# A change to a kernel

A Trainium2 kernel in Tile. Each change is traced through the code before it is run; then its result is given, and at the end why.

## The inputs

From the reference program:

~~~python
D_MODEL = 1024
BATCH = 1
SEQ = 512
DEPTH = 2
MEM_LEN = 256
MIX_WIDTH = D_MODEL
A_WIDTH = MIX_WIDTH // 2
HGRN_HEAD_DIM = 128
HGRN_HEADS = A_WIDTH // HGRN_HEAD_DIM
HGRN_CHUNK = 64
B_WIDTH = MIX_WIDTH - A_WIDTH
CONV_WIDTH = 31
C_WIDTH = MIX_WIDTH // 2
MOBA_HEAD_DIM = 64
MOBA_HEADS = C_WIDTH // MOBA_HEAD_DIM
MOBA_BLOCK = 256
MOBA_TOPK = 3
MOBA_QCHUNK = 64
D_WIDTH = MIX_WIDTH - C_WIDTH
SGU_CHUNK = 128
SGU_GROUPS = 4
SGU_GROUP_DIM = D_WIDTH // SGU_GROUPS
XA_HEADS = 4
XA_HEAD_DIM = D_MODEL // XA_HEADS
FFN_HIDDEN = ((-(-8 * D_MODEL // 3) + 255) // 256) * 256
EVEN_IN = 4 * A_WIDTH + 2 * B_WIDTH
ODD_IN = 3 * C_WIDTH + 2 * D_WIDTH
N_EVEN = (DEPTH + 1) // 2
N_ODD = DEPTH // 2
EPS = 1e-6
kernel_name = 'hybrid_hgrn2_conv_moba_sgu_trunk'
_first_inputs = setup_inputs
_narrow_inputs = setup_inputs
~~~

The reference program's inputs, by name, type and shape:

~~~text
x: float32 [1, 512, 1024]
mem: float32 [1, 256, 1024]
norm_mix: float32 [2, 1024]
norm_xattn: float32 [2, 1024]
norm_ffn: float32 [2, 1024]
mem_norm: float32 [1024]
final_norm: float32 [1024]
w_in_ab: float32 [1, 1024, 3072]
w_out_ab: float32 [1, 1024, 1024]
hgrn_lower_bounds: float32 [3, 512]
hgrn_out_norm: float32 [1, 512]
conv_dw_w: float32 [1, 31, 512]
conv_dw_b: float32 [1, 512]
conv_ln_g: float32 [1, 512]
conv_ln_b: float32 [1, 512]
w_in_cd: float32 [1, 1024, 2560]
w_out_cd: float32 [1, 1024, 1024]
sgu_ln_g: float32 [1, 512]
sgu_ln_b: float32 [1, 512]
sgu_w: float32 [1, 4, 128, 128]
sgu_b: float32 [1, 4, 128]
xa_wq: float32 [2, 1024, 1024]
xa_wkv: float32 [2, 1024, 2048]
xa_wo: float32 [2, 1024, 1024]
ffn_w_in: float32 [2, 1024, 5632]
ffn_w_out: float32 [2, 2816, 1024]
~~~

## The kernel

This version passes the check below. Parts that the changes do not touch are left out, as marked.

~~~python
from contextlib import ExitStack, nullcontext
import concourse.bass as bass
import concourse.tile as tile
from concourse import mybir
from concourse.masks import make_identity
from concourse._compat import with_exitstack
F32 = mybir.dt.float32
F32R = mybir.dt.float32r
I32 = mybir.dt.int32
AF = mybir.ActivationFunctionType
ALU = mybir.AluOpType
AX = mybir.AxisListType
P = 128
D = 1024
KT = D // P
T = 512
NT = T // P
MEM = 256
NM = MEM // P
FH = 2816
COLUMNS, _at = {}, 0
for _name, _n in (("norm_mix", 16), ("norm_xattn", 16), ("norm_ffn", 16), ("mem_norm", 8), ("final_norm", 8),
                  ("hgrn_out_norm", 4), ("conv_dw_b", 4), ("conv_ln_g", 4), ("conv_ln_b", 4), ("sgu_ln_g", 4),
                  ("sgu_ln_b", 4), ("conv_dw_w", 124)):
    COLUMNS[_name] = _at
    _at += _n
EPS = 1e-6
NEG = -3.0e38
SLOTS = 90
RAW_AHEAD = 8
SPLIT_AHEAD = 4
SPLIT_AHEAD_S = 6
SUM_AHEAD = 3
RAW_LIVE = 20
WARM = 2
POOL_CONV = 2
POOL_TAP = 1.8
DVE_TAP = 1.0
Z_LAG = 4
MOBA_S = 1.3
MOBA_T = 1.75
MOBA_LAG = 4
MOBA_AHEAD = 2
HGRN_LAG = 0
XA_Q = 1.5
XA_PV = 2.5
MOBA_O = 0.5
MOBA_PV = 3
SUM_LAG = 5.5
A_CONV = -100
A_Z = -50
A_HGRN = 100
A_MEM = -100
A_NORM = 100
class Inert:
    def __getattr__(self, name):
        return self
    def __call__(self, *args, **kwargs):
        return self
    def __getitem__(self, key):
        return self
class _Joined:
    def __init__(self, a, b):
        self.a, self.b = a, b
    def __len__(self):
        return len(self.a) + len(self.b)
    def __getitem__(self, k):
        if isinstance(k, slice):
            return (self.a + self.b)[k]
        return self.a[k] if k < len(self.a) else self.b[k - len(self.a)]
    def __iter__(self):
        return iter(self.a + self.b)
    def __contains__(self, x):
        return x in self.a or x in self.b
class Trunk:
    def __init__(self, ctx, tc, a, out, units=None):
        self.a, self.out = a, out
        self.dry = units is None
        self.units = [] if self.dry else units
        self.loads, self.raw, self.parts, self.kept = [], {}, [], {}
        self.split_at, self.load_at, self.sum_at, self.live = 0, 0, 0, 0
        self.n, self.streams, self.now, self.n_strassen = 0, [], 0.0, 0
        self.moba_done = 0
        if self.dry:
            self.nc = self.const = self.resid = self.big = self.small = Inert()
            self.psum = self.nc
            return
        self.tc, self.nc = tc, tc.nc
        pool = lambda name, bufs, **k: ctx.enter_context(tc.tile_pool(name=name, bufs=bufs, **k))
        self.const = pool("const", 1)
        self.resid = pool("resid", 1)
        self.big = pool("big", SLOTS)
        self.small = pool("small", 8)
        self.psum = pool("psum", 8, space=bass.MemoryType.PSUM)
    def uid(self, s):
        self.n += 1
        return f"{s}_{self.n}"
    def t(self, s, dt=F32):
        return self.big.tile([P, T], dt, tag="b", name=self.uid(s))
    def pair(self, s):
        return self.t(s + "h", F32R), self.t(s + "l", F32R)
    def ps(self, s):
        return self.psum.tile([P, 512], F32, tag="p", name=self.uid(s))
    def sm(self, s, n, dt=F32):
        return self.small.tile([P, n], dt, tag=f"s{n}", name=self.uid(s))
    def ahead(self, n):
        return nullcontext() if self.dry or not n else self.tc.high_priority(offset=n)
    def weave(self, stream, wait=0, ahead=0):
        self.streams.append([stream, self.now + wait, ahead])
    def tick(self, us):
        self.now += us
        for s in list(self.streams):
            if s[1] <= self.now:
                try:
                    with self.ahead(s[2]):
                        s[1] = self.now + (next(s[0]) or 0)
                except StopIteration:
                    self.streams.remove(s)
    def until(self, done):
        while not done():
            self.tick(0.5)
    def mm3(self, out, lhs, rhs, start, stop):
        seq = ((lhs[0], rhs[0]), (lhs[0], rhs[1]), (lhs[1], rhs[0]))
        for i, (w, x) in enumerate(seq):
            self.nc.tensor.matmul(out, lhsT=w, rhs=x, start=start and i == 0, stop=stop and i == 2,
                                  skip_group_check=True)
    def mm(self, out, lhs, rhs, start=True, stop=True):
        self.nc.tensor.matmul(out, lhsT=lhs, rhs=rhs, start=start, stop=stop, skip_group_check=True)
    def transpose(self, out, src):
        self.nc.tensor.transpose(out, src, self.ident)
    def his(self, *splits):
        for src, (hi, lo) in splits:
            self.nc.scalar.activation(hi, src, AF.Copy)
    def los(self, *splits):
        for src, (hi, lo) in splits:
            self.nc.vector.tensor_sub(lo, src, hi.bitcast(F32))
    def gain_his(self, *splits):
        for src, g, (hi, lo) in splits:
            self.nc.scalar.activation(hi, src, AF.Copy, scale=g)
    def gain_los(self, *splits):
        for src, g, (hi, lo) in splits:
            self.nc.vector.scalar_tensor_tensor(lo, src, g, hi.bitcast(F32), op0=ALU.mult, op1=ALU.subtract)
    def loads_of(self, i):
        item = self.units[i]
        if item[0] == "p":
            return [(i, item[1:])]
        _, unit, q, j, w, ca, cb, width = item
        names = {1: ("11",), 2: ("21",), 6: ("12", "22")}.get(q, ())
        return [((unit, n, j), (w, 2 * j + (n[0] == "2"), 1, cb if n[1] == "2" else ca, width)) for n in names]
    def load_units(self, ahead):
        while self.load_at < len(self.loads) and self.live < ahead:
            key, (w, k0, nk, c0, ncol) = self.loads[self.load_at]
            self.load_at += 1
            self.live += 1
            raw = self.t("wr")
            self.nc.sync.dma_start(raw[:, :nk * ncol].rearrange("p (k c) -> p k c", k=nk),
                                   w[k0 * P:(k0 + nk) * P, c0:c0 + ncol].rearrange("(k p) c -> p k c", p=P))
            self.raw[key] = raw
    def sums(self, i):
        item = self.units[i]
        if item[0] == "p":
            return
        _, unit, q, j, _, _, _, n = item
        nc, at = self.nc, lambda name: self.raw[unit, name, j][:, :n]
        if q in (6, 4):
            self.finish_of(self.raw[unit, "11" if q == 6 else "21", j])
        if q == 6:
            nc.vector.tensor_add(at("11"), at("11"), at("12"))
            self.raw[unit, "6", j] = self.t("w6")
            nc.vector.tensor_add(at("6"), at("11"), at("22"))
        if q == 7:
            nc.gpsimd.tensor_add(at("12"), at("12"), at("22"))
        if q == 4:
            nc.vector.tensor_add(at("21"), at("21"), at("6"))
    def sum_ahead(self, n):
        while self.sum_at < min(n, len(self.units)):
            self.load_for(self.sum_at)
            self.sums(self.sum_at)
            self.sum_at += 1
    def source(self, i):
        item = self.units[i]
        if item[0] == "p":
            self.live -= 1
            return self.raw.pop(i), item[3] * item[5]
        _, unit, q, j, _, _, _, n = item
        at = lambda name: self.raw[unit, name, j]
        if q == 6:
            return at("6"), n
        last = {5: "11", 7: "12", 4: "21", 3: "22"}.get(q)
        if last:
            self.live -= 1
            return self.raw.pop((unit, last, j)), n
        return at({1: "11", 2: "21"}[q]), n
    def first_loads(self, n):
        if not self.dry:
            if not self.loads:
                self.loads = [x for i in range(len(self.units)) for x in self.loads_of(i)]
            self.load_units(n)
    def load_for(self, i):
        while any(key not in self.raw for key, _ in self.loads_of(i)):
            self.load_units(self.live + 1)
    def split_next(self):
        item = self.units[self.split_at]
        self.load_for(self.split_at)
        self.sum_ahead(self.split_at + 1)
        raw, n = self.source(self.split_at)
        self.split_at += 1
        hi, lo = self.pair("w")
        self.his((raw[:, :n], (hi[:, :n], lo[:, :n])))
        self.parts.append([item, hi, lo, raw, n])
    def block(self, item):
        if self.dry:
            self.units.append(item)
            return self.nc, self.nc
        if not self.loads:
            self.loads = [x for i in range(len(self.units)) for x in self.loads_of(i)]
        s = item[0] == "s"
        self.load_units(RAW_LIVE if s else RAW_AHEAD)
        while not self.parts:
            self.split_next()
            self.finish_split()
        got, hi, lo, raw, n = self.parts.pop(0)
        if raw is not None:
            self.los((raw[:, :n], (hi[:, :n], lo[:, :n])))
        assert got[2 if s else 2:] == item[2:], (got, item)
        while self.split_at < len(self.units) and len(self.parts) < (SPLIT_AHEAD_S if s else SPLIT_AHEAD):
            self.split_next()
        if s and self.units[min(self.split_at + SUM_AHEAD, len(self.units) - 1)][0] == "s":
            self.sum_ahead(self.split_at + SUM_AHEAD)
        self.load_units(RAW_LIVE if s else RAW_AHEAD)
        return hi, lo
    def finish_of(self, raw):
        for part in self.parts:
            item, hi, lo, r, n = part
            if r is raw:
                self.los((r[:, :n], (hi[:, :n], lo[:, :n])))
                part[3] = None
    def unit(self, w, k0, nk, c0, ncol):
        hi, lo = self.block(("p", w, k0, nk, c0, ncol))
        shape = lambda x: x if self.dry else x[:, :nk * ncol].rearrange("p (k c) -> p k c", k=nk)
        return shape(hi), shape(lo)
    def finish_split(self):
        for part in self.parts:
            item, hi, lo, raw, n = part
            if raw is not None:
                self.los((raw[:, :n], (hi[:, :n], lo[:, :n])))
                part[3] = None
                return
    def proj_t(self, w, c0, acts, n=T, k0=0, order=None, accs=None, stop=True, size=2):
        begin = accs is None
        if begin:
            accs = [self.ps("pt") for _ in range(2)]
        groups = []
        for k in order or range(len(acts)):
            if groups and len(groups[-1]) < size and groups[-1][-1] == k - 1:
                groups[-1].append(k)
            else:
                groups.append([k])
        for gi, g in enumerate(groups):
            hi, lo = self.unit(w, k0 + g[0], len(g), c0, 256)
            for m in range(2):
                for i, k in enumerate(g):
                    s = slice(m * P, (m + 1) * P)
                    self.mm3(accs[m][:, :n], (hi[:, i, s], lo[:, i, s]), acts[k],
                             start=begin and gi == 0 and i == 0,
                             stop=stop and gi == len(groups) - 1 and i == len(g) - 1)
                    self.finish_split()
                    self.tick(3 * n / 2400)
        return accs
    def proj_tok(self, w, c0, acts, nt=NT):
        accs = [self.ps("pk") for _ in range(nt)]
        for k, (xh, xl) in enumerate(acts):
            hi, lo = self.unit(w, k, 1, c0, 512)
            for t in range(nt):
                s = slice(t * P, (t + 1) * P)
                self.mm3(accs[t], (xh[:, s], xl[:, s]), (hi[:, 0], lo[:, 0]), start=k == 0, stop=k == len(acts) - 1)
                self.finish_split()
                self.tick(0.65)
        return accs
# ... lines 280 to 296 left out
            for p in range(2):
                done(q, p, banks[home, p])
    def constants(self):
        nc, a, c = self.nc, self.a, self.const
        self.zeros = self.t("zeros")
        nc.vector.memset(self.zeros, 0.0)
        self.ident = c.tile([P, P], F32, name="ident")
        if not self.dry:
            make_identity(nc, self.ident)
        def ones(name, v, n):
            o = c.tile([P, n], F32, name=name)
            nc.vector.memset(o, v)
            return o
        self.o1024 = ones("o1024", 1.0 / 1024, 1)
        self.o512 = ones("o512", 1.0 / 512, P)
        self.o128 = ones("o128", 1.0 / 128, 1)
        self.mhalf = ones("mhalf", -0.5, 4)
        cols = a["columns"]
        self.cols = c.tile([P, cols.shape[1]], F32, name="cols")
        nc.scalar.dma_start(self.cols, cols)
        self.cw = self.cols[:, COLUMNS["conv_dw_w"]:]
    def vcol(self, name, k):
        i = COLUMNS[name] + k
        return self.cols[:, i:i + 1]
    def masks(self):
        g, c = self.nc.gpsimd, self.const
        self.tri = c.tile([P, 4, P], F32, name="tri")
        g.memset(self.tri, 1.0)
        g.affine_select(out=self.tri, in_=self.tri, compare_op=ALU.is_ge, fill=0.0, base=0,
                        pattern=[[0, 4], [1, P]], channel_multiplier=-1)
        g.memset(self.tri[0:64, :, 64:128], 0.0)
        self.rev = c.tile([P, P], F32, name="rev")
        g.memset(self.rev, 1.0)
        g.affine_select(out=self.rev, in_=self.rev, compare_op=ALU.is_ge, fill=0.0, base=-1,
                        pattern=[[-1, P]], channel_multiplier=1)
        g.memset(self.rev[64:128, 0:64], 0.0)
        self.causal = c.tile([P, T], F32, name="causal")
        g.memset(self.causal, 0.0)
        g.affine_select(out=self.causal, in_=self.causal, compare_op=ALU.is_ge, fill=NEG, base=T - P,
                        pattern=[[-1, T]], channel_multiplier=1)
    def lower_bound(self):
        nc = self.nc
        hb = [self.t("hb") for _ in range(3)]
        for i in range(3):
            nc.sync.dma_start(hb[i], self.a["hgrn_lower_bounds"][0 + i].partition_broadcast(P))
        m = self.t("hm")
        yield 12
        nc.vector.tensor_max(m, hb[0], hb[1])
        nc.vector.tensor_max(m, m, hb[2])
        for i in range(3):
            nc.vector.tensor_sub(hb[i], hb[i], m)
        yield 3
        for i in range(3):
            nc.scalar.activation(hb[i], hb[i], AF.Exp)
        yield 3
        nc.vector.tensor_add(m, hb[0], hb[1])
        nc.vector.tensor_add(m, m, hb[2])
        yield 1
        for i in range(4):
            s = slice(i * P, (i + 1) * P)
            nc.vector.reciprocal(m[:, s], m[:, s])
            yield 1
        nc.vector.tensor_mul(hb[0], hb[0], m)
        nc.vector.tensor_scalar(hb[1], hb[0], -1.0, 1.0, op0=ALU.mult, op1=ALU.add)
        self.lb, self.oml = hb[0], hb[1]
    def tok_rstd(self, ms, n, s):
        e, r = self.sm(s + "e", 4), self.sm(s + "r", 4)
        self.nc.vector.tensor_scalar(e[:, :n], ms, EPS, None, op0=ALU.add)
        self.nc.gpsimd.tensor_tensor(r[:, :n], e[:, :n], self.mhalf[:, :n], op=ALU.pow)
        return r
    def spread(self, r, n=NT):
        ps = self.ps("spread")
        for t in range(n):
            self.transpose(ps[:, t * P:(t + 1) * P], r[:, t:t + 1].to_broadcast([P, P]))
        return ps
    def colsum_tok(self, srcs, ones, n=NT):
        ps = self.ps("cst")
        for i, src in enumerate(srcs):
            for t in range(n):
                self.mm(ps[:, t:t + 1], src[:, t * P:(t + 1) * P], ones[:, :1], start=i == 0 and t == 0,
                        stop=i == len(srcs) - 1)
        return ps
    def square(self, k):
        nc = self.nc
        if self.ssum is None:
            self.ssum = self.t("ssum")
            nc.scalar.activation(self.ssum, self.x[k], AF.Square)
        else:
            sq = self.t("sq")
            nc.scalar.activation(sq, self.x[k], AF.Square)
            nc.gpsimd.tensor_add(self.ssum, self.ssum, sq)
    def new_x(self):
        self.xg, self.ssum = [None] * KT, None
        self.xc = [None] * 4
    def x_norm(self, every=True):
        self.r = self.rb = None
        yield SUM_LAG
        r = self.tok_rstd(self.colsum_tok([self.ssum], self.o1024)[:, :NT], NT, "xn")
        if every:
            yield 2
            ps = self.spread(r)
            rb = self.t("rb")
            self.nc.vector.tensor_copy(rb, ps)
            self.rb = rb
        self.r = r
    def load_x(self):
        nc = self.nc
        self.xpair = [self.resid.tile([P, 2, T], F32, name=f"x{k}", tag=f"x{k}") for k in range(KT // 2)]
# ... lines 405 to 415 left out
        for k in range(0, KT, 2):
            parts = []
            for i in (k, k + 1):
                self.xg[i] = self.pair("xg")
                parts.append((self.x[i], self.vcol("norm_mix", i), self.xg[i]))
            self.gain_his(*parts)
            self.gain_los(*parts)
        def squares():
            for k in range(KT):
                self.square(k)
                yield 1.2
            self.weave(self.x_norm(), 2.5, A_NORM)
# ... lines 428 to 430 left out
    def out_proj(self, w, acts, g, order=None, k0=0, partial=False, late=None):
# ... lines 432 to 435 left out
        def done(mp, accs):
# ... lines 437 to 445 left out
            elif g is not None:
                parts = []
                for k in pairs:
                    self.xg[k] = self.pair("xg")
                    parts.append((self.x[k], self.vcol(g[0], g[1] * KT + k), self.xg[k]))
                self.gain_his(*parts)
# ... lines 452 to 470 left out
    def combine(self, mp, g):
        nc = self.nc
        a, b = slice(0, T // 2), slice(T // 2, T)
        g0, g1, c = self.t("g0"), self.t("g1"), self.t("c56")
        for i, f in enumerate((g0, g1)):
            k = 2 * mp + i
            nc.scalar.activation(f, self.x[k], AF.Copy, scale=self.vcol(g[0], g[1] * KT + k))
        if mp % 2 == 0:
            self.c3 = self.t("c3"), self.pair("a3")
        c3, p3 = self.c3
        h = b if mp % 2 else a
        nc.vector.tensor_sub(c[:, a], g0[:, b], g1[:, b])
        nc.vector.tensor_sub(g0[:, b], g0[:, a], g0[:, b])
        nc.gpsimd.tensor_sub(c[:, b], c[:, a], g0[:, a])
        nc.gpsimd.tensor_add(c3[:, h], g1[:, a], c[:, b])
        pairs = [self.pair("xc") for _ in range(3)]
        splits = list(zip((g0, g1, c), pairs)) + [(c3[:, h], tuple(x[:, h] for x in p3))]
        self.his(*splits)
        self.los(*splits)
        part = lambda pr, s: tuple(x[:, s] for x in pr)
        self.xc[mp] = {1: part(pairs[0], a), 7: part(pairs[0], b), 2: part(pairs[1], a), 4: part(pairs[1], b),
                       5: part(pairs[2], a), 6: part(pairs[2], b), 3: part(p3, h)}
    def mem_prep(self):
        nc = self.nc
        self.mem = None
        mt = [self.t("mem") for _ in range(KT // 2)]
        halves = [slice(i * MEM, (i + 1) * MEM) for i in range(2)]
        for kp in range(KT // 2):
            nc.scalar.dma_start(mt[kp].rearrange("p (k m) -> p k m", k=2),
                                self.a["mem"][2 * kp * P:(2 * kp + 2) * P, :].rearrange("(k p) m -> p k m", p=P))
        yield 6
        sqs = [self.t("msq") for _ in range(KT // 2)]
        for kp in range(KT // 2):
            nc.scalar.activation(sqs[kp], mt[kp], AF.Square)
            if kp:
                nc.gpsimd.tensor_add(sqs[0], sqs[0], sqs[kp])
            yield 1
        acts = []
        for kp in range(KT // 2):
            hi, lo = self.pair("mg")
            parts = [(mt[kp][:, s], self.vcol("mem_norm", 2 * kp + i), (hi[:, s], lo[:, s]))
                     for i, s in enumerate(halves)]
            self.gain_his(*parts)
            yield 1
            self.gain_los(*parts)
            acts += [p[2] for p in parts]
            yield 1
        r = self.tok_rstd(self.colsum_tok([sqs[0][:, s] for s in halves], self.o1024, NM)[:, :NM], NM, "mr")
        yield 4
        rm = self.const.tile([P, NM], F32, name="rm")
        nc.vector.tensor_copy(rm, r[:, :NM])
        rmb = self.const.tile([P, MEM], F32, name="rmb")
        nc.vector.tensor_copy(rmb, self.spread(rm, NM)[:, :MEM])
        self.mem, self.mem_r = acts, (rm, rmb)
    def mem_again(self):
        nc = self.nc
        self.mem = None
        halves = [slice(i * MEM, (i + 1) * MEM) for i in range(2)]
        acts = []
        for kp in range(KT // 2):
            mt = self.t("mem")
            nc.scalar.dma_start(mt.rearrange("p (k m) -> p k m", k=2),
                                self.a["mem"][2 * kp * P:(2 * kp + 2) * P, :].rearrange("(k p) m -> p k m", p=P))
            yield 4
            hi, lo = self.pair("mg")
            parts = [(mt[:, s], self.vcol("mem_norm", 2 * kp + i), (hi[:, s], lo[:, s]))
                     for i, s in enumerate(halves)]
            self.gain_his(*parts)
            yield 1
            self.gain_los(*parts)
            acts += [p[2] for p in parts]
            yield 1
        self.mem = acts
    def mem_kv(self, l):
        nc = self.nc
        w = self.a["xa_wkv"][l]
        self.until(lambda: self.mem is not None)
        acts, (rm, rmb) = self.mem, self.mem_r
        kT = []
        for hp in range(KT // 2):
            accs = self.proj_t(w, hp * 256, acts, n=MEM)
            hi, lo = self.pair("kT")
            f = self.t("kf")
            ss = [slice(i * MEM, (i + 1) * MEM) for i in range(2)]
            for i in range(2):
                nc.vector.tensor_mul(f[:, ss[i]], accs[i][:, :MEM], rmb)
            self.his((f, (hi, lo)))
            self.los((f, (hi, lo)))
            kT += [(hi[:, s], lo[:, s]) for s in ss]
        v = [[None] * 2 for _ in range(NM)]
        for half in range(2):
            accs = self.proj_tok(w, D + half * 512, acts, nt=NM)
            parts = []
            for t in range(NM):
                v[t][half] = self.pair("vx")
                parts.append((accs[t], rm[:, t:t + 1], v[t][half]))
            self.gain_his(*parts)
            self.gain_los(*parts)
        self.kv = kT, v
    def cross_head(self, h, q, rs, nrs, o):
        nc = self.nc
        kT, v = self.kv
        halves = [slice(i * MEM, (i + 1) * MEM) for i in range(2)]
        ps = []
        def norm(p, su):
            ri = self.sm("ri", 2)
            nc.vector.reciprocal(ri, su)
            for i, s in enumerate(halves):
                nc.gpsimd.tensor_scalar(p[:, s], p[:, s], ri[:, i:i + 1], 1.0, op0=ALU.mult, op1=ALU.mult)
            ps.append(p)
        for tp in range(NT // 2):
            sc = self.ps("sc")
            for i in range(2):
                ts = slice((2 * tp + i) * P, (2 * tp + i + 1) * P)
                for k in range(2):
                    self.mm3(sc[:, halves[i]], (q[k][0][:, ts], q[k][1][:, ts]), kT[2 * h + k],
                             start=k == 0, stop=k == 1)
            mx, nb, su = (self.sm(s, 2) for s in ("mx", "nb", "su"))
            nc.vector.reduce_max(mx, sc.rearrange("p (a b) -> p a b", a=2), axis=AX.X)
            nc.vector.tensor_mul(nb, mx, nrs[:, 2 * tp:2 * tp + 2])
            p = self.t("p")
            for i, s in enumerate(halves):
                nc.scalar.activation(p[:, s], sc[:, s], AF.Exp, bias=nb[:, i:i + 1],
                                     scale=rs[:, 2 * tp + i:2 * tp + i + 1], accum_out=su[:, i:i + 1])
            yield 1.3
            norm(p, su)
        yield 1.5
        pt = [self.ps("pt") for _ in range(NM)]
        for tp in range(NT // 2):
            for i in range(2):
                for m in range(NM):
                    t = 2 * tp + i
                    self.transpose(pt[m][:, t * P:(t + 1) * P], ps[tp][:, i * MEM + m * P:i * MEM + (m + 1) * P])
            if tp == 0:
                yield 0.5
        pT = [self.pair("pT") for _ in range(NM)]
        splits = [(pt[m], pT[m]) for m in range(NM)]
        self.his(*splits)
# ... lines 609 to 612 left out
        for e in range(2):
            c = h * 256 + e * P
            half, cs = c // 512, slice(c % 512, c % 512 + P)
            for m in range(NM):
                self.mm3(ac[e], (v[m][half][0][:, cs], v[m][half][1][:, cs]), pT[m], start=m == 0, stop=m == NM - 1)
            if e == 0:
                yield 0
        out = [self.pair("o") for _ in range(2)]
        splits = [(ac[e], out[e]) for e in range(2)]
        self.his(*splits)
# ... lines 623 to 625 left out
    def cross(self, l):
# ... lines 627 to 630 left out
        for h in range(4):
            accs = self.proj_t(wq, h * 256, self.xg)
            q = [self.pair("q") for _ in range(2)]
            splits = [(accs[i], q[i]) for i in range(2)]
            self.his(*splits)
# ... lines 636 to 643 left out
    def ffn_unit(self, w, c, width, h):
        nc = self.nc
        xc, n = self.xc, width
        late, held = [], {}
        def done(q, p, bank):
            late.append((q, p, bank))
            if q != 1:
                self.until(lambda: self.r is not None)
            if self.r is not None:
                flush()
        def flush():
            for q, p, bank in late:
                evict(q, p, bank[:, :n])
            late.clear()
        def evict(q, p, bank):
# ... lines 659 to 672 left out
            elif q == 4:
                s = self.t("fs")[:, :n]
                nc.vector.scalar_tensor_tensor(s, bank, r2, held[7, p], op0=ALU.mult, op1=ALU.add)
                nc.scalar.activation(s, s, AF.Silu)
                nc.gpsimd.tensor_mul(h[p + 2], h[p + 2], s)
            else:
                h[p] = self.t("fh")[:, :n]
                nc.vector.scalar_tensor_tensor(h[p], bank, r1, held[6, p], op0=ALU.mult, op1=ALU.subtract)
                nc.gpsimd.tensor_mul(h[p], h[p], held[2, p])
        self.strassen(w, c, FH + c, width, xc, done)
    def hidden(self, h, nk, out):
        for k in range(nk):
            ps = self.ps("ht")
            for t in range(NT):
                self.transpose(ps[:, t * P:(t + 1) * P], h[t][:, k * P:(k + 1) * P])
            pr = self.pair("h")
            self.his((ps, pr))
            yield 1
            self.los((ps, pr))
            out[k] = pr
            yield 1.5
# ... lines 694 to 710 left out
    def conv(self, i, c, out):
# ... lines 712 to 716 left out
        for s in range(1, 31):
            if i < POOL_CONV:
                m = self.t("cm")
                nc.scalar.activation(m[:, s:], c[:, :T - s], AF.Copy, scale=wk(30 - s))
                nc.gpsimd.tensor_add(o[:, s:], o[:, s:], m[:, s:])
            else:
                nc.vector.scalar_tensor_tensor(o[:, s:], c[:, :T - s], wk(30 - s), o[:, s:],
# ... lines 724 to 728 left out
    def convs(self, c, out, which):
        for i in which:
            while c[i] is None:
                yield 0
            yield from self.conv(i, c[i], out)
    def conv_norm(self, cv, o):
# ... lines 735 to 749 left out
        for i in range(4):
            sqs.append(self.t("csq"))
            nc.scalar.activation(sqs[i], cv[i], AF.Square)
            if i:
                nc.gpsimd.tensor_add(sqs[0], sqs[0], sqs[i])
        yield 6
        r = self.tok_rstd(self.colsum_tok(sqs[:1], self.o512)[:, :NT], NT, "cn")
# ... lines 757 to 760 left out
        for i in range(4):
            nc.vector.tensor_mul(cv[i], cv[i], rb)
            splits.append((cv[i], self.pair("ob")))
        yield 1
        for i in range(4):
# ... lines 766 to 769 left out
        for i in range(4):
            self.los(splits[i])
            o[4 + i] = splits[i][1]
            yield 0
    def hgrn_head(self, h, q, sg, lnf, kf, kd, v, out):
        nc = self.nc
        hs = slice(h * P, (h + 1) * P)
        am = self.t("am")
        nc.gpsimd.memset(am, 0.0)
        cum = self.ps("cum")
        for t in range(NT):
# ... lines 781 to 789 left out
        at = [banks[n % 2][:, (n // 2) * P:(n // 2 + 1) * P] for n in range(7)]
        for n in range(7):
            half = slice(64 * (n % 2), 64 * (n % 2) + 64)
            self.mm(at[n], kd[n // 2][half, hs], v[n // 2][half, hs])
        nc.vector.tensor_mul(en, kfT, en)
        nc.vector.tensor_mul(q, q, ep)
# ... lines 796 to 828 left out
        nc.vector.tensor_mul(o, o, ps)
        pr = self.pair("oa")
        self.his((o, pr))
        yield 1
        self.los((o, pr))
        out[h] = pr
    def mixer0(self):
# ... lines 836 to 841 left out
        for cp in range(2):
            bb = self.proj_t(w, 2560 + cp * 256, xg, size=2)
            if cp == 0:
                aa = self.proj_t(w, 2048, xg)
                self.until(lambda: self.rb is not None)
                self.weave(self.mem_prep(), 0, A_MEM)
            s = [self.t("gb") for _ in range(2)]
            for i in range(2):
                nc.vector.tensor_mul(s[i], bb[i], self.rb)
                nc.scalar.activation(s[i], s[i], AF.Sigmoid)
            if cp:
                aa = self.proj_t(w, 2048 + cp * 256, xg)
            for i in range(2):
                c = self.t("c")
                nc.vector.tensor_mul(c, aa[i], self.rb)
                nc.vector.tensor_mul(c, c, s[i])
                cv[2 * cp + i] = c
        ff = self.proj_tok(w, 512, xg)
        kf = [self.t("f") for _ in range(NT)]
        for t in range(NT):
            nc.scalar.activation(kf[t], ff[t], AF.Sigmoid, scale=self.r[:, t:t + 1])
        lnf, kd, v = [], [], []
        def gates():
            for t in range(NT):
                nc.vector.tensor_mul(kf[t], kf[t], self.oml)
                nc.vector.tensor_add(kf[t], kf[t], self.lb)
                yield 1
            for t in range(NT):
                lnf.append(self.t("lnf"))
                nc.scalar.activation(lnf[t], kf[t], AF.Ln)
            yield 2.6
            for t in range(NT):
                nc.vector.tensor_scalar(kf[t], kf[t], -1.0, 1.0, op0=ALU.mult, op1=ALU.add)
            for t in range(NT):
                ps = self.ps("rev")
                self.mm(ps, self.rev, lnf[t])
                k = self.t("kd")
                nc.scalar.activation(k, ps, AF.Exp)
                yield 1.3
                nc.vector.tensor_mul(k, k, kf[t])
                kd.append(k)
        self.until(lambda: self.lb is not None)
        self.weave(gates(), 1)
        ii = self.proj_tok(w, 1024, xg)
        for t in range(NT):
            vt = self.t("v")
            nc.scalar.activation(vt, ii[t], AF.Copy, scale=self.r[:, t:t + 1])
            v.append(vt)
        o = [None] * KT
        for hp in range(2):
            gg = self.proj_t(w, 1536 + hp * 256, xg)
            sg, q = [], []
            for i in range(2):
                g = self.t("sg")
                nc.vector.tensor_mul(g, gg[i], self.rb)
                nc.scalar.activation(g, g, AF.Silu)
                sg.append(g)
            qq = self.proj_t(w, hp * 256, xg)
            for i in range(2):
                g = self.t("hq")
                nc.vector.tensor_mul(g, qq[i], self.rb)
                nc.scalar.activation(g, g, AF.Silu)
                q.append(g)
            self.until(lambda: len(kd) == NT)
            for i in range(2):
                self.weave(self.hgrn_head(2 * hp + i, q[i], sg[i], lnf, kf, kd, v, o), HGRN_LAG * i, A_HGRN)
        self.weave(self.conv_norm(cvo, o))
        self.mem_kv(0)
        self.until(lambda: None not in o[:4])
        self.out_proj(self.a["w_out_ab"][0], o, ("norm_xattn", 0), late=4)
    def moba_scores(self, q, k, rs, nrs, p):
        nc = self.nc
        def norm(pt, n, su):
            ri = self.sm("mri", 1)
            nc.vector.reciprocal(ri, su)
            nc.gpsimd.tensor_scalar(pt[:, :n], pt[:, :n], ri, 1.0, op0=ALU.mult, op1=ALU.mult)
        for h in range(8):
            while q[h // 2] is None or h - self.moba_done > MOBA_AHEAD:
# ... lines 920 to 924 left out
            for t in range(NT):
# ... lines 926 to 931 left out
                mx, nb, su = (self.sm(s, 1) for s in ("mmx", "mnb", "msu"))
                nc.vector.tensor_tensor_reduce(out=ps[:, :n], in0=ps[:, :n], in1=self.causal[:, T - n:], op0=ALU.add,
                                               op1=ALU.max, scale=1.0, scalar=NEG, accum_out=mx)
                nc.vector.tensor_mul(nb, mx, nrs[:, t:t + 1])
                pt = self.t("mp")
# ... lines 937 to 941 left out
    def moba(self, p, v, o):
# ... lines 943 to 945 left out
        for h in range(8):
# ... lines 947 to 956 left out
            for b, js in enumerate(((0,), (1, 3), (2,))):
# ... lines 958 to 964 left out
                self.los(*splits)
                hi, lo = self.pair("mpT")
                splits = [(ps[:, :n], (hi[:, :n], lo[:, :n]))]
                self.his(*splits)
# ... lines 969 to 982 left out
            if e == 0:
                f = self.t("mo")
            g, sides = self.t("mg"), (slice(0, 64), slice(64, 128))
            nc.scalar.copy(g[sides[e]], ac[sides[1 - e]])
            yield MOBA_O
            nc.vector.tensor_add(f[sides[e]], ac[sides[e]], g[sides[e]])
            if e:
                pr = self.pair("oc")
                self.his((f, pr))
                yield 1
                self.los((f, pr))
                o[h // 2] = pr
    def stack_v(self, v, half):
        vz = self.t("vz", F32R)
        both = vz.rearrange("p (h i d) -> p h i d", h=4, i=2)
        fs = v[:, half * 256:(half + 1) * 256].rearrange("p (h d) -> p h d", h=4)
        self.nc.scalar.activation(both[:, :, 0], fs, AF.Copy)
        self.nc.vector.tensor_sub(both[:, :, 1], fs, both[:, :, 0].bitcast(F32))
        return vz
    def sgu_constants(self):
        nc, a = self.nc, self.a
        self.sgu = None
        sbb, ws, ones = self.t("sbb"), self.t("ws"), self.t("ones")
        nc.gpsimd.dma_start(sbb, a["sgu_b"][0].rearrange("g t -> (g t)").partition_broadcast(P))
        g4 = ws.rearrange("p (g s) -> p g s", g=4)
        nc.gpsimd.dma_start(g4, a["sgu_w"])
        nc.gpsimd.memset(ones, 1.0)
        nc.gpsimd.affine_select(out=g4, in_=g4, compare_op=ALU.is_ge, fill=0.0, base=0,
                                pattern=[[0, 4], [1, P]], channel_multiplier=-1)
        yield 10
        ps = self.ps("sws")
        self.mm(ps, ones[:, :P], ws)
        yield 1
        for g in range(4):
            s = slice(g * P, (g + 1) * P)
            nc.vector.scalar_tensor_tensor(sbb[:, s], ps[:, s], self.vcol("sgu_ln_b", g), sbb[:, s],
                                           op0=ALU.mult, op1=ALU.add)
        self.sgu = ws, sbb
    def mixer1(self):
        nc, a = self.nc, self.a
        w = a["w_in_cd"][0]
        xg = self.xg
        self.weave(self.sgu_constants())
        self.weave(self.mem_again(), 20)
        q, k = [None] * 4, [None] * 4
        o = [None] * KT
        sides = slice(0, 64), slice(64, 128)
        def keys(pp):
            kk = self.proj_t(w, 512 + pp * 256, xg)
            self.until(lambda: self.rb is not None)
            for i in range(2):
                f = self.t("mk")
                nc.vector.tensor_mul(f, kk[i], self.rb)
                both, lo = [self.t("mkh", F32R) for _ in range(2)], self.t("mkl", F32R)
                for e, s in enumerate(sides):
                    self.his((f[s], (both[e][s], None)))
                    self.los((f[s], (both[e][s], lo[s])))
                for e, s in enumerate(sides):
                    self.his((f[s], (both[e][sides[1 - e]], None)))
                k[2 * pp + i] = both, lo
        def queries(pp):
            qq = self.proj_t(w, pp * 256, xg)
            for i in range(2):
                both = [self.t("mq", F32R) for _ in range(2)]
                splits = [(qq[i][s], (both[e][s], both[e][sides[1 - e]])) for e, s in enumerate(sides)]
                self.his(*splits)
                self.los(*splits)
                q[2 * pp + i] = both
        self.weave(self.x_norm(), 0, A_NORM)
        keys(0)
        rs, nrs = self.sm("mrs", 4), self.sm("mnrs", 4)
        nc.vector.tensor_scalar(rs, self.r, 0.125, None, op0=ALU.mult)
        nc.vector.tensor_scalar(nrs, self.r, -0.125, None, op0=ALU.mult)
        vv = self.proj_tok(w, 1024, xg)
        v = []
        for t in range(NT):
            f = self.t("mv")
            nc.scalar.activation(f, vv[t], AF.Copy, scale=self.r[:, t:t + 1])
            v.append(f)
# ... lines 1062 to 1082 left out
        def znorm():
            for t in range(NT):
# ... lines 1085 to 1090 left out
                nc.vector.tensor_scalar(e, mv.rearrange("p (g b) -> p g b", b=2)[:, :, 1], EPS, None, op0=ALU.add)
                nc.gpsimd.tensor_tensor(rz, e, self.mhalf, op=ALU.pow)
                yield 1.5
                for g in range(4):
# ... lines 1095 to 1099 left out
        def gates():
            for g in range(4):
                while not ready:
                    yield 0.5
                ws, sbb = self.sgu
                ps = self.ps("mix")
                for t in range(NT):
                    self.mm(ps[:, t * P:(t + 1) * P], zn[t][:, g * P:(g + 1) * P], ws[:, g * P:(g + 1) * P])
                yield 1
                m = self.t("m")
                nc.vector.scalar_tensor_tensor(
                    m.rearrange("p (a b) -> p a b", a=4), ps.rearrange("p (a b) -> p a b", a=4),
                    self.vcol("sgu_ln_g", g), sbb[:, None, g * P:(g + 1) * P].to_broadcast([P, 4, P]),
                    op0=ALU.mult, op1=ALU.add)
                nc.gpsimd.tensor_mul(m, m, us[g])
                pr = self.pair("od")
                self.his((m, pr))
                yield 1
# ... lines 1118 to 1124 left out
    def finish(self):
        nc = self.nc
        w, mp, acts, k0 = self.tail
        units = []
        def half(ts):
            accs = []
            for m in range(2):
                s = slice(m * P, (m + 1) * P)
                accs.append(self.ps("pt"))
                for u, k in enumerate(range(0, len(acts), 2)):
                    if u == len(units):
                        units.append(self.unit(w, k0 + k, min(2, len(acts) - k), mp * 256, 256))
                    hi, lo = units[u]
                    for i, (xh, xl) in enumerate(acts[k:k + 2]):
# ... lines 1139 to 1143 left out
        def norm(ts, accs):
# ... lines 1145 to 1156 left out
            for kp in (3, 0, 1, 2):
                for k in (2 * kp, 2 * kp + 1):
# ... lines 1159 to 1162 left out
                    elif kp < 2 and k % 2:
                        nc.gpsimd.tensor_mul(x, x, rb[:, :256])
                    else:
                        nc.vector.tensor_mul(x, x, ps[:, :256])
                nc.sync.dma_start(self.out[2 * kp * P:(2 * kp + 2) * P, ts].rearrange("(k p) t -> p k t", p=P),
                                  self.xpair[kp][:, :, ts])
        for h in range(2):
            ts = slice(h * 256, (h + 1) * 256)
            self.weave(norm(ts, half(ts)))
        self.until(lambda: not self.streams)
    def run(self):
        self.lb = None
        self.load_x()
        self.mixer0()
        self.cross(0)
        self.ffn(0)
        self.mixer1()
        self.cross(1)
        self.ffn(1)
        self.finish()
@with_exitstack
def trunk_kernel(ctx: ExitStack, tc: tile.TileContext, a, out):
    plan = Trunk(ctx, tc, a, out)
    plan.run()
    real = Trunk(ctx, tc, a, out, plan.units)
    with tc.manual_schedule(engines={tc.nc.tensor.engine}):
        real.run()
_INS = ['hgrn_lower_bounds', 'w_in_ab', 'w_out_ab', 'w_in_cd', 'w_out_cd', 'sgu_b',
        'xa_wq', 'xa_wkv', 'xa_wo', 'ffn_w_in', 'ffn_w_out']
def lay_out(inputs):
    import numpy as np
    arrays = {name: np.ascontiguousarray(inputs[name]) for name in _INS}
    arrays["x"] = np.ascontiguousarray(np.asarray(inputs["x"])[0].T)
    arrays["mem"] = np.ascontiguousarray(np.asarray(inputs["mem"])[0].T)
    arrays["columns"] = np.ascontiguousarray(
        np.concatenate([np.asarray(inputs[name]).reshape(-1, P) for name in COLUMNS]).T)
    arrays["sgu_w"] = np.ascontiguousarray(np.asarray(inputs["sgu_w"])[0].transpose(2, 0, 1))
    return arrays
def lay_back(out):
    import numpy as np
    return np.ascontiguousarray(out.T)[None]
def kernel(**inputs):
    import concourse.bacc as _bacc
    import concourse.tile as _tile
    from concourse import mybir as _mybir
    from concourse.bass_utils import run_bass_kernel_spmd as _run
    nc = _bacc.Bacc("TRN2", target_bir_lowering=False, num_devices=1)
    arrays, args = {}, {}
    for name, a in lay_out(inputs).items():
        arrays[f"in_{name}_dram"] = a
        args[name] = nc.dram_tensor(f"in_{name}_dram", a.shape, _mybir.dt.from_np(a.dtype), kind="ExternalInput").ap()
    out = nc.dram_tensor("out_0_dram", (D, T), _mybir.dt.float32, kind="ExternalOutput").ap()
# ... lines 1215 to 1219 left out
~~~

## The check

Each version is built for the chip and then run in the instruction-level simulator with its race detector on. The run must end, and the outputs must be finite and agree with the reference within bounds. A version can fail by a data race, a semaphore race, a deadlock, NaN or inf, wrong values, a read of memory that it has not written, or a refusal by the build. The simulator fills memory that was never written with NaN and refuses most reads of bytes that still belong to an earlier tile. Tile gives a tile its slot at its first write; tiles of one tag take their slots in the order in which the code first writes them, while other ready work may be reordered; a deadlock over slots is found when the kernel is built. The race detector takes semaphore waits and drains, with what follows from them, as order. Queue order serves between TensorE's matmuls and transposes, except in the row-tile case below; on another engine it does not order a compute instruction's write after an earlier compute instruction's read, whatever the distance. It also counts as data races, when nothing orders them, two engines on one PSUM bank and 32-partition quadrant, reads included; two matmuls from different row tiles of one tiling mode into one bank and quadrant; and two Pool instructions in which different Q7 cores both read or both write the same 16 partitions, the cores being counted from each operand's start partition. A wait on an engine's compute instruction covers its earlier compute instructions. Most reads of SBUF or PSUM bytes last written under another tensor's name are refused, padding included.

## Change 1, to the kernel above

~~~diff
--- before.py
+++ after.py
@@ -26,7 +26,9 @@
     _at += _n
 EPS = 1e-6
 NEG = -3.0e38
-SLOTS = 90
+SLOTS = 50
+RAW_SLOTS = 26
+SPLIT_SLOTS = 14
 RAW_AHEAD = 8
 SPLIT_AHEAD = 4
 SPLIT_AHEAD_S = 6
@@ -82,7 +84,7 @@
         self.n, self.streams, self.now, self.n_strassen = 0, [], 0.0, 0
         self.moba_done = 0
         if self.dry:
-            self.nc = self.const = self.resid = self.big = self.small = Inert()
+            self.nc = self.const = self.resid = self.big = self.wraw = self.wsplit = self.small = Inert()
             self.psum = self.nc
             return
         self.tc, self.nc = tc, tc.nc
@@ -90,6 +92,8 @@
         self.const = pool("const", 1)
         self.resid = pool("resid", 1)
         self.big = pool("big", SLOTS)
+        self.wraw = pool("wraw", RAW_SLOTS)
+        self.wsplit = pool("wsplit", SPLIT_SLOTS)
         self.small = pool("small", 8)
         self.psum = pool("psum", 8, space=bass.MemoryType.PSUM)
     def uid(self, s):
@@ -99,6 +103,8 @@
         return self.big.tile([P, T], dt, tag="b", name=self.uid(s))
     def pair(self, s):
         return self.t(s + "h", F32R), self.t(s + "l", F32R)
+    def w(self, s, dt=F32):
+        return self.wraw.tile([P, T], dt, tag="wr", name=self.uid(s))
     def ps(self, s):
         return self.psum.tile([P, 512], F32, tag="p", name=self.uid(s))
     def sm(self, s, n, dt=F32):
@@ -152,7 +158,7 @@
             key, (w, k0, nk, c0, ncol) = self.loads[self.load_at]
             self.load_at += 1
             self.live += 1
-            raw = self.t("wr")
+            raw = self.w("wr")
             self.nc.sync.dma_start(raw[:, :nk * ncol].rearrange("p (k c) -> p k c", k=nk),
                                    w[k0 * P:(k0 + nk) * P, c0:c0 + ncol].rearrange("(k p) c -> p k c", p=P))
             self.raw[key] = raw
@@ -166,7 +172,7 @@
             self.finish_of(self.raw[unit, "11" if q == 6 else "21", j])
         if q == 6:
             nc.vector.tensor_add(at("11"), at("11"), at("12"))
-            self.raw[unit, "6", j] = self.t("w6")
+            self.raw[unit, "6", j] = self.w("w6")
             nc.vector.tensor_add(at("6"), at("11"), at("22"))
         if q == 7:
             nc.gpsimd.tensor_add(at("12"), at("12"), at("22"))
@@ -205,7 +211,7 @@
         self.sum_ahead(self.split_at + 1)
         raw, n = self.source(self.split_at)
         self.split_at += 1
-        hi, lo = self.pair("w")
+        hi, lo = [self.wsplit.tile([P, T], F32R, tag="ws", name=self.uid("w" + x)) for x in "hl"]
         self.his((raw[:, :n], (hi[:, :n], lo[:, :n])))
         self.parts.append([item, hi, lo, raw, n])
     def block(self, item):
@@ -549,7 +555,7 @@
         kT = []
         for hp in range(KT // 2):
             accs = self.proj_t(w, hp * 256, acts, n=MEM)
-            hi, lo = self.pair("kT")
+            hi, lo = [self.w("kT" + x, F32R) for x in "hl"]
             f = self.t("kf")
             ss = [slice(i * MEM, (i + 1) * MEM) for i in range(2)]
             for i in range(2):
@@ -562,7 +568,7 @@
             accs = self.proj_tok(w, D + half * 512, acts, nt=NM)
             parts = []
             for t in range(NM):
-                v[t][half] = self.pair("vx")
+                v[t][half] = [self.w("vx" + x, F32R) for x in "hl"]
                 parts.append((accs[t], rm[:, t:t + 1], v[t][half]))
             self.gain_his(*parts)
             self.gain_los(*parts)
~~~

### Trace

1. The diff, hunk by hunk.
 - Constants: `SLOTS` goes from 90 to 50; `RAW_SLOTS = 26` and `SPLIT_SLOTS = 14` are added.
 - Dry run: `wraw` and `wsplit` become `Inert`.
 - Pools: `wraw` (tag "wr") and `wsplit` (tag "ws") are opened beside `big` (tag "b").
 - `w()` is a new helper giving a [128, 512] tile of `wraw`.
 - `load_units`: `raw` moves from tag "b" to "wr".
 - `sums`: the "6" tile moves to "wr".
 - `split_next`: hi and lo move to "ws".
 - `mem_kv`: kT (4 pairs) and vx (4 pairs) move to "wr". hi/lo of kT are unpacked from a list, and `v[t][half]` becomes a list.

2. Space. Every tile is [128, 512] of 4 bytes, so 2048 bytes per partition. 50 + 26 + 14 = 90 slots, 184320 bytes, the same total as before. Space closes.

3. Names and types. Does method `w` collide with an attribute? The printed code uses `w` only as a local, such as `w = self.a["xa_wkv"][l]`, so `self.w` is the method. In `mem_kv` the local `w` does not hide `self.w`. In the dry run `self.w` calls `self.wraw.tile`, which is `Inert`. `split_next` is never reached in the dry run, since `block` returns first. `gain_his` unpacks `(hi, lo)`, which a list satisfies, and `v[m][half][0][:, cs]` indexes it. Closed.

4. "ws" with 14 slots. `block` pops one part and refills until `len(self.parts)` is 6 for "s" items: 6 pairs waiting plus 1 in use makes 7 pairs, 14 tiles. For "p" items it is 4 + 1 pairs, 10 tiles. In `finish`, `units` is kept over both halves, so its pairs live together. Their number is `len(acts)` over 2, and `self.tail` is set in lines left out, so that count cannot be formed.

5. "wr" with 26 slots. In "s" blocks, `live` is refilled to 20; "6" tiles are not counted in `live`, and popped raws await `los`. Can 20 + 4 + a few exceed 26? A waiting load is released by pending `los` reads, which need only hi and lo, already written. During `mem_kv` there are 16 kT/vx tiles plus 8 raws, 24, plus popped raws. A raw beyond 26 waits for a `los` that needs no newer "wr" tile. This does not show a cycle.

6. "b" with 50 slots. Are all other tiles at one moment at most 50? `mixer0` is traced. The passing kernel gave everything 90 slots, of which in this phase raws (8) and split pairs (10) took about 18, leaving about 72. Now 50 remain, and kT/vx have not been created yet in this phase, so their move gives nothing back.

7. Count by hand just after the `hp = 0` trip of `mixer0`, before `hp = 1`:
 - `xg`: 8 pairs, 16 tiles. `gg = self.proj_t(w, 1536 + hp * 256, xg)` and `qq` of `hp = 1` still read them.
 - `mem_prep`: `hi, lo = self.pair("mg")` four times, 8 tiles, read by `mem_kv(0)` after the loop. It was woven at `cp = 0`; its yields add to roughly 22 us, and later projections tick 10 us (`proj_t`: 16 ticks of 0.64) or 21 us (`proj_tok`: 32 of 0.65), so it is written long before.
 - `kf`, `lnf`, `kd`, `v`: 4 each, 16 tiles, all passed to `hgrn_head`.
 - `sg` 2 and `q` 2: 4 tiles.
 - conv outputs passed to `conv_norm(cvo, o)`, which runs after the loop: 4 tiles, given that the conv streams have begun all four; their weaving is in lines left out.
 - `rb`: 1, read again by `hp = 1`.
 The sum is 16 + 8 + 16 + 4 + 4 + 1 = 49. Conv inputs and `m` temporaries of convs still running, and `zeros`, come on top: 50 or more.

8. What the heads need then. Two `hgrn_head` streams are woven. Each writes `am` first (`nc.gpsimd.memset(am, 0.0)`), and uses `en`, `kfT`, `ep`, `o` and the pair "oa" as well. Two heads want around ten tiles of tag "b"; `hp = 1` adds two `sg` and two `hq`. The live set approaches 60 and more, which fits the passing version's 72 but not 50.

9. Is the overflow only a wait? A tile waits until an earlier one is released, which is harmless if the release does not depend on it. Candidates for release:
 - conv inputs and temporaries end without TensorE; the 49 above already exclude them.
 - `xg` is released by the last matmul of `qq` for `hp = 1`.
 - `mg` is released in `mem_kv(0)`, later still.
 - conv outputs go in `conv_norm`, woven after the loop.
 - `kf`, `lnf`, `kd`, `v` are read by heads 2 and 3, woven after `hp = 1`.
 - `sg`, `q` of head 0 are released by that head's own end.
 So about one slot comes free without TensorE progress, against several needed.

10. Does TensorE stand behind the blocked tiles? `trunk_kernel` runs under `tc.manual_schedule(engines={tc.nc.tensor.engine})`, so TensorE instructions keep code order. During `gg` and `qq` of `hp = 1`, 32 ticks of 0.64 us are made, and the heads emit their matmuls and transposes between those of the projections. `nc.vector.tensor_mul(en, kfT, en)` and `tensor_mul(q, q, ep)` feed later head work, and `cum` and the `at` banks must be evacuated into new "b" tiles. A head's TensorE instruction that needs such a tile thus sits before the last `qq` matmul. The tile waits for `xg`'s slots, `xg` waits for `qq`, and `qq` waits behind the head's instruction: a cycle. The inner yields of `hgrn_head` are partly left out, but 20 us of ticks leaves ample room for at least its first dependent instruction. First writes within tag "b" keep code order, so no later tile can slip past.

11. Other effects. Data movement is otherwise unchanged, and Tile tracks the dependencies of the new pools as of the old. No race or stale read arises from the move.

12. Weighing. Names, types, total space and the weight pools raise no certain fault. The fixed share of 50 slots for the activations in `mixer0` falls short while the tiles that would be released sit behind TensorE's order. The forecast is a deadlock over slots, found at build. The remaining doubt is in the left-out lines of the conv weaving and `hgrn_head`.

Verdict before the run: it deadlocks (chance of passing: 14 in 100).

### Result

The version deadlocked.

~~~text
DeadlockException: Deadlock detected!
Tile am_303_1365 (needed by I-1366, InstMemset from kernel.py::784) is waiting for a slot of tag 'b' of pool 'big' (bufs=50); all of that tag's slots are held by c_87_410, cv_156_669, cv_225_1013, cv_239_1063, cv_93_425, f_193_878, f_194_879, f_195_880, f_196_881, hq_296_1348, hq_297_1351, kd_223_1002, kd_227_1019, kd_233_1040, kd_235_1052, lnf_214_964, lnf_215_966, lnf_216_968, lnf_217_970, mgh_125_556, mgh_131_583, mgh_138_613, mgh_144_640, mgl_126_557, mgl_132_584, mgl_139_614, mgl_145_641, rb_83_399, sg_274_1241, sg_275_1244, v_250_1131, v_251_1133, v_252_1135, v_253_1137, xgh_11_139, xgh_ [cut]
Tile wh_354_1588 (needed by I-1590, InstActivation from kernel.py::139) is waiting for a slot of tag 'ws' of pool 'wsplit' (bufs=14); all of that tag's slots are held by wh_283_1276, wh_287_1299, wh_291_1323, wh_300_1356, wh_318_1431, wh_327_1473, wh_333_1506, wl_284_1277, wl_288_1300, wl_292_1324, wl_301_1357, wl_319_1432, wl_328_1474, wl_334_1507.
Tile kv_316_1420 (needed by I-1422, InstMatmult from kernel.py::134) is waiting for a slot of tag 'p' of pool 'psum' (bufs=8); all of that tag's slots are held by cum_304_1367, cum_309_1383, kfT_305_1372, kfT_310_1388, kv_314_1409, kv_315_1410, pt_298_1354, pt_299_1355.
If the tiles on a line above must be live at the same time, raise bufs= for their tag or give some of them another tag.
  line 1221, in kernel: with _tile.TileContext(nc) as tc:
~~~

## Trying a fix

Steps 7 to 10 found this fault. In the message's line for `big`, `am_303` waits on all 50 slots. The cut list shows 34 names before `xgh_`; sixteen `xg` tiles fit exactly. The psum and `wsplit` lines follow. `xg` needs `wraw` room, as it dies before `kT`; other activations need more of 90.

~~~diff
--- before.py
+++ after.py
@@ -27,12 +27,12 @@
 EPS = 1e-6
 NEG = -3.0e38
-SLOTS = 50
-RAW_SLOTS = 26
-SPLIT_SLOTS = 14
-RAW_AHEAD = 8
+SLOTS = 56
+RAW_SLOTS = 22
+SPLIT_SLOTS = 12
+RAW_AHEAD = 4
 SPLIT_AHEAD = 4
 SPLIT_AHEAD_S = 6
 SUM_AHEAD = 3
-RAW_LIVE = 20
+RAW_LIVE = 16
 WARM = 2
 POOL_CONV = 2
@@ -104,4 +104,6 @@
     def pair(self, s):
         return self.t(s + "h", F32R), self.t(s + "l", F32R)
+    def wpair(self, s):
+        return self.w(s + "h", F32R), self.w(s + "l", F32R)
     def w(self, s, dt=F32):
         return self.wraw.tile([P, T], dt, tag="wr", name=self.uid(s))
@@ -423,5 +425,5 @@
             parts = []
             for i in (k, k + 1):
-                self.xg[i] = self.pair("xg")
+                self.xg[i] = self.wpair("xg")
                 parts.append((self.x[i], self.vcol("norm_mix", i), self.xg[i]))
             self.gain_his(*parts)
@@ -453,5 +455,5 @@
                 parts = []
                 for k in pairs:
-                    self.xg[k] = self.pair("xg")
+                    self.xg[k] = self.wpair("xg") if g[0] == "norm_mix" else self.pair("xg")
                     parts.append((self.x[k], self.vcol(g[0], g[1] * KT + k), self.xg[k]))
                 self.gain_his(*parts)
~~~

Moving `xg` leaves 34 of the message's tiles in 56 slots, so 22 remain for the heads and the next `sg` and `hq`. The total stays 90. In `wraw`, sixteen residents, four raws and two popped ones make 22; the "s" phase holds sixteen raws and likely four "6" tiles. The weights' lookahead shrinks to match. The risk is `mixer1`, whose largely left-out lines may want more than 56, and the unprinted argument of `first_loads`. Chance of passing: 57 in 100.

The patched version passed the check.

The run confirms that the patched version builds and passes; it was not run on a chip. The patch cures the fault and keeps the three pools, but gives up lookahead: `RAW_AHEAD`, `RAW_LIVE` and `SPLIT_SLOTS` shrink. "`xg` needs `wraw` room" and "other activations need more of 90" state choices as needs. That some call of `out_proj` passes "norm_mix" rests on left-out lines; the printed call passes "norm_xattn", so its `xg` stays in `big`. That the smaller pools suffice in the later phases also rests on left-out lines, and only the run shows it. No hunk was tested alone.

## Why change 1 failed

The rule is Tile's: a tile takes its slot at its first write, in code order within its tag, and a slot comes free only after the last use of the tile in it. Under `manual_schedule` TensorE keeps code order too, so a release that stands behind a matmul never comes if that matmul waits, through other tiles, for the same release. Before the change, one tag of 90 slots lent the activations whatever the weights left idle.

On a chip. The build stops while the instructions are being ordered, so no program exists and nothing reaches a chip.

On a chip. The build stops while the instructions are being ordered, so no program exists and nothing reaches a chip.

The trace in hindsight. Step 7 decided it: its sum of 49 is the held list less one conv input, `c_87`. Step 10 has the cycle; the message adds that the TensorE link is a PSUM bank for `kv_316`.

Step 9, "about one slot comes free", is false: none did, since all 50 were held at a head's first tile. Its "conv inputs and temporaries end without TensorE" fails too: `c_87` was still held.

Step 7's "and `zeros`, come on top" is false if all 16 `xg` tiles are held, as 34 + 16 leaves no room.

Step 8's "around ten tiles" and "approaches 60 and more" were guesses over left-out lines; the patched version passes with 56 slots and `xg` out of the tag, so it does not settle them. Step 8's list for tag "b" is false in `kfT`: the message shows `kfT_305` and `kfT_310` as PSUM tiles of tag 'p'. Step 4's 10 "ws" tiles for "p" items are what the code has open at one point; 14 were held at the stop, because the splits ran ahead of the blocked TensorE.

Step 5's "hi and lo, already written" is false of lo: `his` writes only hi, and `los` makes lo's first write, so a pending `los` can itself wait for a "ws" slot. The message has no line for "wr", so this did not decide the run.

To carry over. When a tag gets fewer slots, as when one shared tag is split into fixed pools, count for each phase the tiles of the tag that stay live until later work of an engine held in code order, and compare that with its `bufs` less the tiles that must be live together before that work can run.
